# A change to a kernel

A Trainium2 kernel in raw Bass. Each change is traced through the code before it is run; then its result is given, and at the end why.

## The inputs

From the reference program:

~~~python
D_MODEL = 1024
BATCH = 1
SEQ = 2048
DEPTH = 1
CHUNK = 64
POOL_WIDTH = D_MODEL // 2
N_POOL_GROUPS = 4
POOL_GROUP = POOL_WIDTH // N_POOL_GROUPS
POOL_WINDOWS = (2, 4, 8, 16)
CONV_WIDTH = D_MODEL // 2
CONV_K = 3
N_BRANCHES = 2
N_EXPERTS = 64
TOP_K = 8
EXPERT_HIDDEN = 256
SHARED_HIDDEN = 256
ROUTED_SCALE = 2.5
ROW_BLOCK = 128
EPS = 1e-6
IN_COLS = POOL_WIDTH + 3 * CONV_WIDTH + N_BRANCHES * D_MODEL
kernel_name = "hybrid_pool_shortconv_moe_block"
_drawn_inputs = setup_inputs
def setup_inputs(seed: int = 0) -> dict:
    key = jax.random.key(seed)
    ks = jax.random.split(key, 24)
    f32 = jnp.float32
    nrm = lambda k, shape, fan_in: jax.random.normal(k, shape, f32) * (fan_in ** -0.5)
    d = D_MODEL
    return {
        "x": jax.random.normal(ks[0], (BATCH, SEQ, d), f32),
        "g_mix": 1.0 + 0.05 * jax.random.normal(ks[1], (d,), f32),
        "w_in": nrm(ks[2], (d, IN_COLS), d),
        "b_gate": 0.05 * jax.random.normal(ks[3], (N_BRANCHES * d,), f32),
        "w_pool_group": nrm(ks[4], (N_POOL_GROUPS, POOL_GROUP, POOL_GROUP), POOL_GROUP),
        "pool_scale": 1.0 + 0.1 * jax.random.normal(ks[5], (POOL_WIDTH,), f32),
        "w_pool_out": nrm(ks[6], (POOL_WIDTH, d), POOL_WIDTH),
        "conv_w": nrm(ks[7], (CONV_K, CONV_WIDTH), CONV_K),
        "w_conv_out": nrm(ks[8], (CONV_WIDTH, d), CONV_WIDTH),
        "w_o": nrm(ks[9], (d, d), d),
        "g_ffn": 1.0 + 0.05 * jax.random.normal(ks[10], (d,), f32),
        "w_router": nrm(ks[11], (d, N_EXPERTS), d),
        "router_bias": 0.01 * jax.random.normal(ks[12], (N_EXPERTS,), f32),
        "e_gate": nrm(ks[13], (N_EXPERTS, d, EXPERT_HIDDEN), d),
        "e_up": nrm(ks[14], (N_EXPERTS, d, EXPERT_HIDDEN), d),
        "e_down": nrm(ks[15], (N_EXPERTS, EXPERT_HIDDEN, d), EXPERT_HIDDEN),
        "s_gate": nrm(ks[16], (d, SHARED_HIDDEN), d),
        "s_up": nrm(ks[17], (d, SHARED_HIDDEN), d),
        "s_down": nrm(ks[18], (SHARED_HIDDEN, d), SHARED_HIDDEN),
        "g_final": 1.0 + 0.05 * jax.random.normal(ks[19], (d,), f32),
    }
def setup_inputs(seed=0):
    import zlib
    import numpy as np
    out = dict(_drawn_inputs(seed))
    spreads = {}
    factors = {}
    for name, (base, spread) in spreads.items():
        noise = np.random.default_rng([zlib.crc32(name.encode()), seed]).standard_normal(out[name].shape)
        drawn = base * np.exp(spread * noise) if base else spread * noise
        out[name] = __import__('jax').numpy.asarray(drawn.astype(out[name].dtype))
    for name, factor in factors.items():
        out[name] = (out[name] * factor).astype(out[name].dtype)
    return out
~~~

## The kernel

This version passes the check below. Parts that the changes do not touch are left out, as marked.

~~~python
from contextlib import ExitStack
from typing import NamedTuple
import numpy as np
import concourse.bass as bass
from concourse import mybir
F32 = mybir.dt.float32
F32R = mybir.dt.float32r
BF16 = mybir.dt.bfloat16
I32 = mybir.dt.int32
U32 = mybir.dt.uint32
ALU = mybir.AluOpType
ACT = mybir.ActivationFunctionType
AX = mybir.AxisListType
P = 128
D = 1024
S = 2048
KD = D // P
T = 512
NCH = S // T
TT = T // P
NT = S // P
# ... lines 22 to 24 left out
MT = D // P
UNITS = 48
MERGE0, BACK0 = 4 * G, 4 * G + 3 * MT
NE = 64
# ... lines 29 to 32 left out
SHARED_BLOCKS = S // P
FILL = TT
FIRST_FILL = SHARED_BLOCKS - TT
SHARED_TILES = [t for t in range(SHARED_BLOCKS) if not FIRST_FILL <= t < FIRST_FILL + FILL]
NSH = len(SHARED_TILES)
PLAIN_AFTER = (0, 2, 4, 6)
LATE = NSH - 3
AHEAD = 6
NBMAX = S * TOPK // P + 2 * NE - 8
NB = NBMAX + AHEAD
NBT = (NB + P - 1) // P
# ... lines 44 to 50 stand in the diff
PIECES = 6
def final_order():
    order = []
    for t, tile in enumerate(SHARED_TILES):
        order.append((tile, t))
        if t in PLAIN_AFTER:
            order.append((FIRST_FILL + PLAIN_AFTER.index(t), None))
    return order
FINAL = final_order()
POS = [f for f, (_, t) in enumerate(FINAL) if t is not None]
# ... lines 61 to 64 left out
class Handover(NamedTuple):
    rows: object
# ... lines 67 to 70 left out
def wait(eng, sem, value):
    if isinstance(value, int) and value <= 0:
        return
    eng.wait_ge(sem, value)
def carry(eng, marks):
    eng.sem_inc(marks[eng.engine.name], 1)
def ds1(i):
    return bass.ds(i, 1)
def inverse_root(nc, pool, dst, src, minus_half):
    nc.gpsimd.tensor_scalar(dst, src, EPS, None, ALU.add)
    pool.drain()
    return nc.gpsimd.tensor_tensor(dst, dst, minus_half[:, :], ALU.pow)
def build(nc, x, units, wgroup, pool_scale, conv_w, b_gate, g_mix, g_ffn, g_final, w_router,
# ... lines 84 to 89 stand in the diff
        def sem(name):
            return ctx.enter_context(nc.semaphore(name))
        marks = {n: sem(f"mark_{n}") for n in ("Pool", "PE", "DVE", "SP", "Activation")}
        table = ctx.enter_context(nc.sbuf_tensor("table", [1, 2 * NB + 2], I32))
        slots = Slots(ctx.enter_context(nc.sbuf_tensor("slot_quarters", [P, NBT * P, Q], I32)),
                      ctx.enter_context(nc.sbuf_tensor("slot_token", [P, NBT * P], F32)),
                      ctx.enter_context(nc.sbuf_tensor("slot_weight", [P, NBT * P], F32)))
        expert_raw = ctx.enter_context(nc.sbuf_tensor("expert_raw", [P, PIECES, D], F32))
        piece_in = [sem(f"piece_in{p}") for p in range(PIECES)]
        hand = Handover(ctx.enter_context(nc.sbuf_tensor("rows_home", [P, 2, D], F32)),
# ... lines 100 to 110 stand in the diff
    x_chunks = x.rearrange("(c i p) d -> c p i d", p=P, i=TT)
    h2_tiles = h2_dram.rearrange("(n p) d -> n p d", p=P)
    list_blocks = lists.rearrange("(b p) two -> b (p two)", p=P)
    with ExitStack() as ctx:
        def sb(name, shape, dt=F32):
            return ctx.enter_context(nc.sbuf_tensor(name, shape, dt))
        ident = sb("eye", [P, P])
        tri = sb("triangle", [P, P])
# ... lines 119 to 121 left out
        gmix = expert_raw[:, 4, :]
        gffn = hand.outs[:, 1, :]
        wr = sb("wr", [P, KD, NE])
# ... lines 125 to 128 left out
        icnt = expert_raw[:, 5, 0:G * HALO].rearrange("p (g t) -> p g t", g=G)
# ... lines 130 to 132 left out
        raw = hand.rows
        uh = [sb(f"uh{s}", [P, KD, P], F32R) for s in range(2)]
        ul = [sb(f"ul{s}", [P, KD, P], F32R) for s in range(2)]
        hh = sb("hh", [P, KD, T], F32R)
        hl = sb("hl", [P, KD, T], F32R)
# ... lines 138 to 143 left out
        xin = [expert_raw[:, s, :] for s in range(2)]
        siga, sigb, csb, pooled = (expert_raw[:, 2 + k // 2, k % 2 * T:(k % 2 + 1) * T]
                                   for k in range(4))
        x2 = sb("x2", [P, TT, D])
        h2 = hand.outs[:, 0, :]
        h2t = sb("h2t", [P, KD, P])
        junk = sb("junk", [P, D], BF16)
# ... lines 151 to 219 left out
        f_out = [x2[:, 0, :], x2[:, 1, :], h2, gffn]
        fx_raw = [raw[:, 0, :].rearrange("p (k t) -> p k t", k=KD), raw[:, 1, :].rearrange("p (k t) -> p k t", k=KD),
                  h2t[:, :, :], raw[:, 0, :].rearrange("p (k t) -> p k t", k=KD)]
# ... lines 223 to 249 left out
        unit_ready = sem("unit_ready")
        unit_done = sem("unit_done")
        x_in = [sem("x_in0"), sem("x_in1")]
# ... lines 253 to 258 stand in the diff
        x_turned = sem("x_turned")
        x_hi = sem("x_hi")
        x_split = sem("x_split")
# ... lines 262 to 281 left out
        y_normed = sem("y_normed")
        y_turned = sem("y_turned")
        y_copied = sem("y_copied")
# ... lines 285 to 336 left out
        def _(sp):
# ... lines 338 to 345 left out
            for i in range(TT - 1):
                sp.dma_start(x2[:, i:i + 1, :], x_chunks[0][:, i:i + 1, :]).then_inc(first_in[i], 16)
                if i == 0:
                    sp.dma_start(gmix[:, :], g_mix).then_inc(gmix_in, 16)
                    sp.dma_start(ident[:, :], ident_in).then_inc(ident_in_sb, 16)
            sp.dma_start(x2[:, TT - 1:TT, :], x_chunks[0][:, TT - 1:TT, :]).then_inc(res_in, 16)
            for k in range(2):
                sp.dma_start(raw[:, k, :], units[k]).then_inc(raw_in[k], 16)
# ... lines 354 to 382 left out
            for w in (4, 5):
                sp.dma_start(xin[w % 2], units[BACK0 + w]).then_inc(tail_in[w % 2], 16)
            load_residual(NCH - 1)
            load_units(NCH - 1, BACK0, BACK0 + 4)
            for w in (6, 7):
                sp.wait_ge(unit_ready, (NCH - 1) * UNITS + BACK0 + w - 3)
                sp.dma_start(raw[:, w % 2, :], units[BACK0 + w]).then_inc(raw_in[w % 2], 16)
            sp.wait_ge(unit_ready, (NCH - 1) * UNITS + BACK0 + 6)
            for p in range(PIECES):
                sp.dma_start(expert_raw[:, p, :], shared[:, p, :]).then_inc(shared_in[p], 16)
            sp.wait_ge(x2_added, NCH * 8 + 4)
            sp.dma_start(acc_chunks[NCH - 1], x2[:, :, :]).then_inc(acc_out, 16)
            for p in range(PIECES):
                sp.wait_ge(shared_ready, p + 1)
                sp.dma_start(expert_raw[:, p, :], experts[0][:, p, :]).then_inc(piece_in[p], 16)
# ... lines 398 to 404 left out
        def _(pool):
# ... lines 406 to 447 left out
            pool.dma_start(acc[S:S + P, :], h2[:, :]).then_inc(dram_set, 16)
# ... lines 449 to 451 left out
            while at < SHARED_LIST * ROWS:
                parts = min(P, (SHARED_LIST * ROWS - at) // P)
                rows = lists[at:at + parts * P, :].rearrange("(p r) two -> p r two", p=parts)
                last = at + parts * P == SHARED_LIST * ROWS
                pool.dma_start(rows, blank[0:parts, :, :]).then_inc(list_out if last else dram_set, 16)
# ... lines 457 to 459 left out
            for i in range(S // P + 1):
                if not FIRST_FILL <= i < FIRST_FILL + FILL:
                    pool.dma_start(acc_odd[i * P:(i + 1) * P, :], h2[:, :]).then_inc(dram_set, 16)
# ... lines 463 to 503 left out
            pool.wait_ge(list_out, 16 * TOPK * NT + 16)
# ... lines 505 to 514 left out
            pool.wait_ge(h2_out, 16 * NT + 16)
            pool.wait_ge(first_idx, 1)
            carry(pool, marks)
            for g in range(Q):
                nc.gpsimd.indirect_dma_start(
                    hand.rows[:, 0, g * DQ:(g + 1) * DQ], None, h2_quarters,
                    bass.IndirectOffsetOnAxis(ap=hand.index[0][:, g:g + 1], axis=0)
                    ).then_inc(hand.xs_in[0], 16)
            for f in range(2, FILL):
                pool.wait_ge(fill_y, f + 1)
                carry(pool, marks)
                pool.dma_start(acc_odd[(FIRST_FILL + f) * P:(FIRST_FILL + f + 1) * P, :], f_out[f]
                               ).then_inc(hand.y_out[f - 2], 16)
        @block.tensor
        def _(pe):
# ... lines 530 to 557 left out
            def turn_y(n):
                pe.wait_ge(y_normed, n + 1)
                pe.wait_ge(y_copied, n + 1)
# ... lines 561 to 565 left out
            def router(n, rows=h2t):
                pe.wait_ge(y_copied, n + 2)
# ... lines 568 to 772 left out
            for t in range(NBT):
                w = min(P, NB - t * P)
                pe.wait_ge(block_in[t], 16)
                nc.tensor.transpose(slot_tok[:, t * P:t * P + w], block_tok[0:w, t, :], ident[0:w, 0:w])
                last = nc.tensor.transpose(slot_wgt[:, t * P:t * P + w],
                                           block_list[0:w, t, :].bitcast(F32).rearrange(
                                               "b (p two) -> b p two", two=2)[:, :, 1], ident[0:w, 0:w])
# ... lines 780 to 782 left out
            for g in range(Q):
                last = nc.tensor.matmul(slot_spread[g], spread[:, g, :], slots.token[:, 0:NB],
# ... lines 785 to 790 left out
        def _(act):
            def copy(dst, src, **kw):
                return nc.scalar.activation(dst, src, ACT.Copy, **kw)
            def split_hi(u, k):
                s = k % 2
                if isinstance(u, int):
                    act.wait_ge(raw_in[s], 16 * (u // 2 + 1))
                wait(act, unit_done, u - 1)
                copy(uh[s][:, :, :].rearrange("p k n -> p (k n)"), raw[:, s, :]).then_inc(unit_hi, 1)
            def split_next(base, k):
                u = base + k + 2
                if not isinstance(u, int):
                    act.wait_ge(raw_in[k % 2], 8 * base + 16 * (k // 2 + 2))
                split_hi(u, k)
            def square(src, col, signal):
                act.drain()
                nc.scalar.activation(junk[:, :], src, ACT.Square, scale=float(D) ** -0.5,
                                     accum_out=mean[:, col]).then_inc(signal, 1)
            def x_high(n, tok):
                act.wait_ge(x_turned, n + 1)
                copy(hh[:, :, tok], ps_t8[:, :, :]).then_inc(x_hi, 1)
            def y_square(i, added, col=YCOL):
                act.wait_ge(x2_added, added)
                src = x2[:, i, :] if isinstance(i, int) else x2[:, ds1(i), :].rearrange(
                    "p a d -> p (a d)")
                carry(act, marks)
                square(src, slice(col, col + 1), y_mean)
# ... lines 818 to 829 stand in the diff
                nc.scalar.activation(sc[:, :], banks[2][:, 0:NE], ACT.Sigmoid).then_inc(scored, 1)
            def a_high(c, g):
                act.wait_ge(mixed_done, c * G + g + 1)
                copy(ah[:, g, :], ps_a[:, :], scale=pscale[:, g:g + 1]).then_inc(a_hi, 1)
            def front(c, before=None):
# ... lines 835 to 851 left out
                with act.Fori(0, MT // 2) as i:
                    if before is not None:
                        y_square(i, c * 8 + 4)
                    for d in range(2):
# ... lines 856 to 864 left out
                            split_hi(ub + (k + j + 2), k + j)
                        if before is not None and d == 0:
                            y_copy(i + before * TT)
# ... lines 868 to 873 stand in the diff
                with act.Fori(0, 2) as h:
                    for v in range(4):
                        ub = h * 4 + base
                        act.wait_ge(raw_in[v % 2], 8 * ub + 16 * (v // 2 + 2))
                        split_hi(ub + (v + 2), v)
                        if v % 2 == 0:
                            s = v // 2
                            x_high(h * 2 + ((c + 1) * TT + s), bass.ds(h * (2 * P) + s * P, P))
                            act.wait_ge(x_in[1 - s], h * 16 + ((c + 1) * (8 * TT) + 16 * (s - 1)))
                            carry(act, marks)
# ... lines 884 to 888 left out
            act.sem_inc(y_copied, 1)
            act.sem_inc(scored, 1)
            for i in range(TT):
                act.wait_ge(first_in[i] if i < TT - 1 else res_in, 16)
                carry(act, marks)
# ... lines 894 to 902 left out
            act.wait_ge(const_in, NCONST)
            copy(tri_flag[:, :], tri[:, :])
            copy(one_flag[:, :], ones[:, :])
# ... lines 906 to 911 stand in the diff
            front(0)
            back(0)
            with act.Fori(0, NCH - 2) as b:
# ... lines 915 to 931 left out
            def shared_high(p):
# ... lines 933 to 935 left out
                copy(sh_h[p], expert_raw[:, p, :].rearrange("p (a n) -> p a n", a=2)).then_inc(shared_hi, 1)
            def fill_high(f):
                act.wait_ge(y_copied, n + f + 2)
                act.wait_ge(half_done, 7 if f < 2 else 8)
                copy(fx_h[f], fx_raw[f]).then_inc(fill_hi, 1)
            def fill_sigmoid(f):
                act.wait_ge(fill_gated, f + 1)
                if f == 1:
                    act.wait_ge(logits_done, NT + 1)
                if f == 2:
                    act.wait_ge(fill_hid, 1)
                if f == 3:
                    act.wait_ge(dest_ready, NT + 1)
# ... lines 949 to 952 left out
            def fill_output(f):
                act.wait_ge(fill_down, f + 1)
                act.wait_ge(acc_out, 16 * NCH)
                carry(act, marks)
                for b in range(2):
                    last = copy(f_out[f][:, b * 512:(b + 1) * 512], f_y[f][b])
                last.then_inc(fill_y, 1)
# ... lines 960 to 966 stand in the diff
            tail_square(1)
            tail_copy(0)
            score(n)
# ... lines 970 to 995 left out
            act.wait_ge(h2_out, 16 * NT + 16)
# ... lines 997 to 999 left out
        def _(dve):
            V = nc.vector
            def split_lo(u, k):
                s = k % 2
                dve.wait_ge(unit_hi, u + 1)
                V.tensor_tensor(ul[s][:, :, :].rearrange("p k n -> p (k n)"), raw[:, s, :],
# ... lines 1006 to 1117 left out
            def place(n, dest=dest):
# ... lines 1119 to 1127 left out
                V.scalar_tensor_tensor(out=dest[:, :], in0=idxf[:, :], scalar=float(ROWS),
                                       in1=r8[:, :], op0=ALU.mult, op1=ALU.add).then_inc(dest_ready, 1)
# ... lines 1130 to 1244 left out
            def add_half(g):
# ... lines 1246 to 1248 left out
                V.tensor_tensor(part, part, sums[g % 4], ALU.add).then_inc(x2_added, 1)
            def tail_eps(q):
                col = slice(YTAIL + q, YTAIL + q + 1)
                dve.wait_ge(y_mean, n + q + 1)
                V.tensor_scalar(mean[:, col], mean[:, col], EPS, None, ALU.add).then_inc(y_eps, 1)
# ... lines 1254 to 1270 left out
            def fill_low(f):
                dve.wait_ge(fill_hi, f + 1)
                V.tensor_tensor(fx_l[f], fx_raw[f], fx_h[f], ALU.subtract).then_inc(fill_split, 1)
# ... lines 1274 to 1353 left out
            V.tensor_tensor(row_f, row_f, past, ALU.add)
# ... lines 1355 to 1360 left out
            V.tensor_copy(table[:, 0:NB], eid_ps)
            V.tensor_scalar(eid_f[:, :], eid_ps, 1.0, None, ALU.add)
            V.tensor_tensor(first_f[:, :], first_ps, iota_j[0:1, :], ALU.is_equal)
            V.tensor_scalar(over[0:1, :], eid_ps, NE - 0.5, None, ALU.is_lt)
            V.tensor_copy(table[:, 2 * NB:2 * NB + 1], first_ps[:, NB - 1:NB]).then_inc(tab_read, 1)
            dve.drain()
            V.tensor_tensor(first_f[:, :], first_f[:, :], over[0:1, :], ALU.mult)
            V.tensor_scalar(table[:, 2 * NB + 1:2 * NB + 2], table[:, 2 * NB:2 * NB + 1], 1, None,
                            ALU.logical_shift_right)
            dve.drain()
            V.tensor_tensor(table[:, NB:2 * NB], first_f[:, :], eid_f[:, :], ALU.mult)
            fill_hidden(3)
            V.tensor_copy(quarter[:, :], part_i[:, :])
            for g in range(Q):
                V.tensor_copy(spread[:, g, :].rearrange("p (q t) -> p q t", q=Q),
                              ident[:, None, g * (P // Q):(g + 1) * (P // Q)].to_broadcast([P, Q, P // Q]))
# ... lines 1377 to 1385 left out
            V.tensor_copy(slots.token[:, 0:NB], slot_tok).then_inc(tok_ready, 1)
            V.tensor_copy(slots.weight[:, 0:NB], slot_wgt)
            dve.wait_ge(tok_spread, 1)
            for s in range(2):
                for g in range(Q):
                    last = V.tensor_scalar(hand.index[s][:, g:g + 1], slot_spread[g][:, s:s + 1], float(Q),
                                           quarter[:, 0:1], ALU.mult, ALU.add)
                last.then_inc(first_idx, 1)
            for g in range(Q):
# ... lines 1395 to 1401 stand in the diff
    KP = KD // 2
    PQ = P // Q
    with ExitStack() as ctx:
        def sb(name, shape, dt=F32):
            return ctx.enter_context(nc.sbuf_tensor(name, shape, dt))
        ident = sb("eye2", [P, P])
        wh = sb("expert_hi", [P, 2 * PIECES, D], F32R)
        wl = sb("expert_lo", [P, 2 * PIECES, D], F32R)
        xs = [hand.rows[:, s, :] for s in range(2)]
        xt = [sb(f"xt{s}", [P, D]) for s in range(2)]
        xh = [sb(f"xh{s}", [P, KD, P], F32R) for s in range(2)]
        xl = [sb(f"xl{s}", [P, KD, P], F32R) for s in range(2)]
        sg = sb("sg", [P, H])
        hid = sb("hid", [P, H])
# ... lines 1416 to 1423 stand in the diff
        sidx = [sb(f"sidx{s}", [P, 1], I32) for s in range(2)]
        mean = sb("mean2", [P, 3])
        rstd = sb("rstd2", [P, 2])
# ... lines 1427 to 1429 left out
        ps_y = [ctx.enter_context(nc.psum_tensor(f"ps_y{s}", [P, D], F32)) for s in range(2)]
# ... lines 1431 to 1435 left out
        xs_in = hand.xs_in
        xs_turned = sem("xs_turned")
        xs_hi = sem("xs_hi")
        xs_split = sem("xs_split")
# ... lines 1440 to 1444 left out
        hid_split = sem("hid_split")
        down_done = sem("down_done")
        y_ready = sem("y_ready")
# ... lines 1448 to 1453 stand in the diff
        z_eps = sem("z_eps")
        z_mean = sem("z_mean")
        z_rstd = sem("z_rstd")
        z_normed = sem("z_normed")
        block = ctx.enter_context(nc.Block())
        def pairs(eng):
            return eng.value_load(table[0:1, 2 * NB + 1:2 * NB + 2], min_val=NE,
                                  max_val=NBMAX // 2)
        def expert_of(eng, j):
            at = slice(j, j + 1) if isinstance(j, int) else ds1(j)
            return eng.value_load(table[0:1, at], min_val=0, max_val=NE)
        def opened(eng, j):
            at = slice(j + NB, j + NB + 1) if isinstance(j, int) else bass.ds(j + NB, 1)
            return eng.value_load(table[0:1, at], min_val=0, max_val=NE)
        @block.sync
        def _(sp):
            def load_expert(e):
                for p in range(PIECES):
                    wait(sp, piece_ready, (e - 1) * PIECES + p + 1)
                    src = experts[e] if isinstance(e, int) else experts[ds1(e % (NE + 1))].rearrange(
                        "a p f d -> p (a f) d")
                    sp.dma_start(raw[:, p, :], src[:, p, :]).then_inc(piece_in[p], 16)
            sp.dma_start(ident[:, :], ident_in).then_inc(ident_ready, 16)
            load_expert(1)
            sp.dma_start(gfin[:, :], g_final).then_inc(gfin_in, 16)
# ... lines 1479 to 1485 left out
            for p in range(PIECES):
                sp.wait_ge(piece_in[p], 16 * (NE + 2))
            sp.wait_ge(piece_ready, (NE + 1) * PIECES)
            sp.wait_ge(y_out[0], n * 16 + 16)
            carry(sp, marks)
            def load_even(t):
                k = t % TILES
                if t >= TILES:
# ... lines 1494 to 1508 stand in the diff
            sp.dma_start(out_tiles[FINAL[NT - 2][0]], tile_acc[(NT - 2) % TILES][:, :]).then_inc(last_out, 16)
            for h in range(2):
                half = slice(h * (D // 2), (h + 1) * (D // 2))
                sp.wait_ge(z_normed, NT + h)
                sp.dma_start(out_tiles[FINAL[NT - 1][0]][:, half], tile_acc[(NT - 1) % TILES][:, half]
# ... lines 1514 to 1516 left out
        def _(pool):
            def gather(s, **bound):
                for g in range(Q):
                    nc.gpsimd.indirect_dma_start(
                        xs[s][:, g * DQ:(g + 1) * DQ], None, h2_quarters,
                        bass.IndirectOffsetOnAxis(ap=gidx[s][:, g:g + 1], axis=0), **bound
                        ).then_inc(xs_in[s], 16)
            def gather_routed(s):
                gather(s, bounds_check=S * Q - 1, oob_is_err=False)
            def scatter(s):
                nc.gpsimd.indirect_dma_start(
                    accs[s], bass.IndirectOffsetOnAxis(ap=sidx[s][:, 0:1], axis=0), y[s][:, :], None,
                    bounds_check=S - 1, oob_is_err=False, compute_op=ALU.add).then_inc(y_out[s], 16)
            nc.gpsimd.memset(minus_half[:, :], -0.5)
            gather(1)
            for j in range(2, 6):
                pool.wait_ge(idx_ready, j + 1)
                pool.wait_ge(xs_turned, j - 1)
                gather_routed(j % 2)
            n = pairs(pool)
            def add_rows(b, s, landed):
                pool.wait_ge(y_ready, b + 3)
                pool.wait_ge(y_out[s], landed)
                carry(pool, marks)
                scatter(s)
            def fetch_rows(j, s):
                pool.wait_ge(idx_ready, j + 1)
                pool.wait_ge(xs_turned, j - 1)
                carry(pool, marks)
# ... lines 1546 to 1555 left out
            def store(t):
# ... lines 1557 to 1559 left out
                pool.dma_start(out_tiles[FINAL[t][0]], tile_acc[k][:, :]).then_inc(tile_out[k], 16)
            pool.drain()
            for t in range(NT - 2):
                if FINAL[t][1] is None:
                    continue
                tile_root(t)
                plain = FINAL[t + 1][1] is None
# ... lines 1567 to 1571 left out
            tile_root(NT - 2)
            tile_root(NT - 1)
            for k in range(TILES):
                pool.wait_ge(tile_out[k], len(range(k, NT - 2, TILES)) * 16)
        @block.tensor
        def _(pe):
# ... lines 1578 to 1581 left out
            def piece(slot, p):
                if isinstance(slot, int):
                    return wh[:, slot * PIECES + p, :], wl[:, slot * PIECES + p, :]
                return tuple(w[:, ds1(slot * PIECES + p), :].rearrange("q a f -> q (a f)")
                             for w in (wh, wl))
            def gate_up(j, s, e):
                pe.wait_ge(xs_split, j + 1)
                wait(pe, hid_ready, j - 1)
                slot = e % 2
                for p in range(KP):
                    if p in (0, KP - 1) or isinstance(j, int) and j == 0:
                        ready = p + 1 if isinstance(j, int) and j == 0 or p else KP - 1
                        pe.wait_ge(piece_ready, e * PIECES + ready)
                    ph_, pl_ = piece(slot, p)
                    for b in range(2):
                        kd = 2 * p + b
                        last = three(ps_gu[s][:, :], xh[s][:, kd, :], xl[s][:, kd, :],
                                     ph_[:, b * 512:(b + 1) * 512], pl_[:, b * 512:(b + 1) * 512],
                                     kd == 0, kd == KD - 1)
                last.then_inc(gu_done, 1)
            def down(j, s, e, shared=None):
                pe.wait_ge(hid_split, j + 1)
# ... lines 1604 to 1610 stand in the diff
                    for b in range(2):
                        for kk in range(2):
                            ph_, pl_ = piece(slot, KP + kk)
                            last = three(ps_y[s][:, b * 512:(b + 1) * 512], hth[s][:, kk, :],
# ... lines 1615 to 1625 left out
            def turn_hidden(j):
                pe.wait_ge(hid_ready, j + 1)
                wait(pe, hid_split, j)
                for kk in range(2):
                    last = nc.tensor.transpose(ps_h[:, kk, :], hid[:, kk * P:(kk + 1) * P], ident[:, :])
# ... lines 1631 to 1646 left out
            for t in range(NSH):
                if t + 2 < NSH:
                    gate_up(n * 2 + (t + 2), t % 2, NE)
                if t + 1 < NSH:
# ... lines 1651 to 1653 left out
        def _(act):
            def copy(dst, src, **kw):
                return nc.scalar.activation(dst, src, ACT.Copy, **kw)
            def pieces_hi(e, lo, hi, j):
# ... lines 1658 to 1660 left out
                    act.wait_ge(down_done, j + 1)
                for p in range(lo, hi):
                    act.wait_ge(piece_in[p], (e + 1) * 16)
                    at = (e % 2) * PIECES + p
# ... lines 1665 to 1672 stand in the diff
                act.wait_ge(gu_done, j + 1)
                wait(act, hid_ready, j)
                nc.scalar.activation(sg[:, :], ps_gu[s][:, 0:H], ACT.Sigmoid).then_inc(gate_sig, 1)
# ... lines 1676 to 1679 left out
            def output(j, s, added):
                act.wait_ge(down_done, j + 2)
                act.wait_ge(y_out[s], added)
                copy(sidx[s][:, :], slots.token[:, ds1(j)])
                copy(y[s][:, :], ps_y[s][:, :], scale=slots.weight[:, ds1(j)]).then_inc(y_ready, 1)
            act.sem_inc(y_ready, 2)
            pieces_hi(0, 0, 1, 0)
            x_high(0, 0)
            pieces_hi(0, 1, PIECES, 0)
            x_high(1, 1)
            gate_sigmoid(0, 0)
            x_high(2, 0)
            pieces_hi(1, 0, 3, 0)
            n = pairs(act)
            def turn(j, s, added=None):
                gate_sigmoid(j, s)
                x_high(j + 2, s)
                before = opened(act, j - 1)
                with act.If(before > 0):
                    pieces_hi(before, 3, KP, j)
                hidden_high(j - 1, 1 - s)
                if added is not None:
                    output(j - 2, s, added)
                with act.If(before > 0):
                    pieces_hi(before, KP, PIECES, j - 1)
# ... lines 1705 to 1707 left out
            turn(1, 1)
            with act.Fori(0, n) as i:
                for d in (2, 3):
# ... lines 1711 to 1717 stand in the diff
                nc.scalar.activation(junk[:, :], tile_acc[k][:, :], ACT.Square, scale=float(D) ** -0.5,
                                     accum_out=mean[:, s:s + 1]).then_inc(z_mean, 1)
# ... lines 1720 to 1726 stand in the diff
                nc.scalar.activation(junk[:, half], tile_acc[t % TILES][:, half], ACT.Square,
# ... lines 1728 to 1749 stand in the diff
            square(NT - 2)
            for h in range(2):
                square_half(h)
        @block.vector
        def _(dve):
            V = nc.vector
            def pieces_lo(e, lo, hi):
                for p in range(lo, hi):
                    dve.wait_ge(piece_hi, e * PIECES + (p + 1))
                    at = (e % 2) * PIECES + p
                    h_, l_ = (w[:, at, :] if isinstance(at, int) else w[:, ds1(at), :].rearrange(
                        "q a f -> q (a f)") for w in (wh, wl))
                    V.tensor_tensor(l_, raw[:, p, :], h_, ALU.subtract).then_inc(piece_ready, 1)
            def x_turn(j, s, filled, signal=xs_in):
                dve.wait_ge(signal[s], filled)
                V.transpose(xt[s][:, :].rearrange("p (k g t) -> p g k t", k=KD, g=Q),
                            xs[s][:, :].rearrange("p (g k t) -> p g k t", g=Q, k=KD)).then_inc(xs_turned, 1)
            def x_index(j, s):
                at = slots.quarters[:, j, :] if isinstance(j, int) else slots.quarters[
                    :, ds1(j), :].rearrange("p a q -> p (a q)")
                V.tensor_copy(gidx[s][:, :], at).then_inc(idx_ready, 1)
            def x_low(j, s):
                dve.wait_ge(xs_hi, j + 1)
                V.tensor_tensor(xl[s][:, :, :].rearrange("p k t -> p (k t)"), xt[s][:, :],
                                xh[s][:, :, :].rearrange("p k t -> p (k t)"), ALU.subtract
                                ).then_inc(xs_split, 1)
# ... lines 1776 to 1787 left out
            x_turn(0, 0, 64)
# ... lines 1789 to 1792 left out
            x_turn(1, 1, 64)
# ... lines 1794 to 1796 left out
            x_turn(2, 0, 128)
# ... lines 1798 to 1800 left out
            x_turn(3, 1, 128)
# ... lines 1802 to 1805 left out
            with dve.Fori(0, n) as i:
                for d in (1, 2):
# ... lines 1808 to 1811 left out
                    before = opened(dve, j - 1)
                    with dve.If(before > 0):
                        pieces_lo(before, 3, KP)
                    hidden_low(j - 1, 1 - s)
                    x_turn(j + 3, 1 - s, i * 64 + (192 if d == 1 else 192))
                    x_index(j + 5, 1 - s)
                    with dve.If(before > 0):
                        pieces_lo(before, KP, PIECES)
                    e = opened(dve, j)
                    with dve.If(e > 0):
# ... lines 1822 to 1829 stand in the diff
                dve.wait_ge(down_done, n * 2 + (t + 2))
                V.tensor_tensor(tile_acc[k][:, :], tile_acc[k][:, :], ps_y[s][:, :], ALU.add
                                ).then_inc(z_added, 1)
            def add_half(h):
                t = NT - 1
                half = slice(h * (D // 2), (h + 1) * (D // 2))
                acc_half = tile_acc[t % TILES][:, half]
                dve.wait_ge(down_done, n * 2 + (NSH + 1 + h))
                V.tensor_tensor(acc_half, acc_half, ps_y[(NSH - 1) % 2][:, half], ALU.add).then_inc(z_added, 1)
            def add_eps(t):
                s = t % 2
                dve.wait_ge(z_mean, t + 1)
                V.tensor_scalar(mean[:, s:s + 1], mean[:, s:s + 1], EPS, None, ALU.add).then_inc(z_eps, 1)
            def scale(t, cols=slice(0, D)):
                s, k = t % 2, t % TILES
                dve.wait_ge(z_rstd, t + 1)
                V.scalar_tensor_tensor(out=tile_acc[k][:, cols], in0=tile_acc[k][:, cols],
                                       scalar=rstd[:, s:s + 1], in1=gfin[:, cols], op0=ALU.mult, op1=ALU.mult
                                       ).then_inc(z_normed, 1)
            for t in range(1, NSH):
                hidden(n * 2 + t, t % 2)
                plain = t - 3 in PLAIN_AFTER
                if 3 <= t <= LATE:
                    add_eps(POS[t - 3])
                    if plain:
                        add_eps(POS[t - 3] + 1)
# ... lines 1856 to 1866 stand in the diff
                    sum_tile(POS[t - 2])
# ... lines 1868 to 1874 stand in the diff
                        scale(POS[t - 3] + 1)
                if t == LATE:
                    sum_tile(POS[t - 1])
                if LATE <= t < NSH - 1:
                    add_eps(POS[t - 2])
                    scale(POS[t - 2])
            hidden_low(n * 2 + (NSH - 1), (NSH - 1) % 2)
            sum_tile(NT - 1)
            add_eps(NT - 3)
            add_shared(NSH - 2)
            scale(NT - 3)
            for h in range(2):
                add_half(h)
            add_eps(NT - 2)
            dve.wait_ge(z_mean, NT + 1)
            V.tensor_scalar(mean[:, 1:2], mean[:, 1:2], mean[:, 2:3], EPS, ALU.add, ALU.add
                            ).then_inc(z_eps, 1)
            scale(NT - 2)
            for h in range(2):
                scale(NT - 1, slice(h * (D // 2), (h + 1) * (D // 2)))
def lay_out(x, g_mix, w_in, b_gate, w_pool_group, pool_scale, w_pool_out, conv_w, w_conv_out, w_o,
            g_ffn, w_router, router_bias, e_gate, e_up, e_down, s_gate, s_up, s_down, g_final):
    a = {k: np.asarray(v) for k, v in locals().items()}
    rows = lambda v: np.ascontiguousarray(np.broadcast_to(v.reshape(1, -1), (P, v.size)))
# ... lines 1899 to 1903 left out
    units = []
    for q in range(G):
        units += [column(w_in, o[n] + q) for n in (0, 2, 3, 1)]
    for m in range(MT):
        units += [column(w_in, o[4] + m), column(w_in, o[5] + m),
                  np.concatenate([column(a["w_pool_out"], m), column(a["w_conv_out"], m)], axis=1)]
    wo = slices(a["w_o"])
    for h in range(2):
        for v in range(4):
            units.append(wo[:, 2 * v:2 * v + 2, h * 512:(h + 1) * 512])
    units = np.stack([u.reshape(P, D) for u in units])
# ... lines 1915 to 1919 left out
    experts = np.empty((NE + 1, P, PIECES, D), np.float32)
    experts[NE] = expert(a["s_gate"], a["s_up"], a["s_down"])
    for e in range(NE):
        experts[e] = expert(a["e_gate"][e], a["e_up"][e], a["e_down"][e])
    shared_gu = np.concatenate([slices(a["s_gate"]), slices(a["s_up"])], axis=2).reshape(P, KD // 2, D)
    shared = np.ascontiguousarray(np.concatenate([shared_gu, slices(a["s_down"])], axis=1))
# ... lines 1926 to 1960 left out
~~~

## The check

Each version is built for the chip and then run in the instruction-level simulator with its race detector on. The run must end, and the outputs must be finite and agree with the reference within bounds. A version can fail by a data race, a semaphore race, a deadlock, NaN or inf, wrong values, a read of memory that it has not written, or a refusal by the build. The simulator fills memory that was never written with NaN and refuses most reads of bytes that still belong to an earlier tile.

## Change 1, to the kernel above

~~~diff
--- before.py
+++ after.py
@@ -44,7 +44,8 @@
 LINE = 16
 Q = 4
 DQ = D // Q
-TILES = 5
+TILES = 7
+ODDS = 4
 ROWS = S
 LISTS = NE + 2
 SHARED_LIST = NE + 1
@@ -84,6 +85,7 @@
           router_bias, experts, shared, inv_count, ident, tri, iotas, out):
     acc = nc.dram_tensor("acc", [S + P, D], F32, kind="Internal").ap()
     h2_dram = nc.dram_tensor("h2_dram", [S + P, D], F32, kind="Internal").ap()
+    turned = nc.dram_tensor("turned", [FIRST_FILL + 1, D, P], F32, kind="Internal").ap()
     acc_odd = nc.dram_tensor("acc_odd", [S + P, D], F32, kind="Internal").ap()
     lists = nc.dram_tensor("lists", [LISTS * ROWS, 2], I32, kind="Internal").ap()
     with ExitStack() as ctx:
@@ -100,11 +102,11 @@
                         ctx.enter_context(nc.sbuf_tensor("outs_home", [P, 2, D], F32)),
                         [ctx.enter_context(nc.sbuf_tensor(f"gidx{s}", [P, Q], I32)) for s in range(2)],
                         [sem(f"xs_in{s}") for s in range(2)], [sem(f"y_out{s}") for s in range(2)])
-        route(nc, sem, marks, table, slots, hand, expert_raw, piece_in, experts, shared, acc, acc_odd, h2_dram, lists, x, units,
+        route(nc, sem, marks, table, slots, hand, expert_raw, piece_in, experts, shared, turned, acc, acc_odd, h2_dram, lists, x, units,
               wgroup, pool_scale, conv_w, b_gate, g_mix, g_ffn, w_router, router_bias, inv_count, ident, tri, iotas)
-        mixture(nc, sem, marks, table, slots, hand, expert_raw, piece_in, (acc, acc_odd), h2_dram, experts, ident,
+        mixture(nc, sem, marks, table, slots, hand, expert_raw, piece_in, (acc, acc_odd), turned, h2_dram, experts, ident,
                 g_final, out)
-def route(nc, sem, marks, table, slots, hand, expert_raw, piece_in, experts, shared, acc, acc_odd, h2_dram, lists, x, units,
+def route(nc, sem, marks, table, slots, hand, expert_raw, piece_in, experts, shared, turned, acc, acc_odd, h2_dram, lists, x, units,
           wgroup, pool_scale, conv_w, b_gate, g_mix, g_ffn, w_router, router_bias, inv_count, ident_in, tri_in, iotas):
     x_tiles = x.rearrange("(n p) d -> n p d", p=P)
     acc_chunks = acc[0:S, :].rearrange("(c i p) d -> c p i d", p=P, i=TT)
@@ -253,6 +255,7 @@
         res_in = sem("res_in")
         acc_out = sem("acc_out")
         h2_out = sem("h2_out")
+        turned_out = sem("turned_out")
         x_mean = sem("x_mean")
         x_rstd = sem("x_rstd")
         x_normed = sem("x_normed")
@@ -818,12 +821,19 @@
             def y_copy(n, rows=h2t):
                 act.wait_ge(y_turned, n + 1)
                 act.wait_ge(logits_done, n + 1)
+                if rows is h2t:
+                    act.wait_ge(turned_out, min(n, FIRST_FILL) * 16 + 16 if isinstance(n, int) else n * 16 + 16)
                 for b in range(2):
                     last = copy(rows[:, 4 * b:4 * b + 4, :], banks[b][:, :].rearrange("p (k t) -> p k t", k=4))
                 last.then_inc(y_copied, 1)
                 act.dma_start(h2_tiles[n] if isinstance(n, int) else
                               h2_tiles[ds1(n)].rearrange("a p d -> p (a d)"),
                               h2[:, :]).then_inc(h2_out, 16)
+            def store_turned(n):
+                act.wait_ge(y_copied, n + 2)
+                carry(act, marks)
+                act.dma_start(turned[ds1(n)].rearrange("o (k p) t -> p (o k) t", p=P), h2t[:, :, :]
+                              ).then_inc(turned_out, 16)
             def score(n):
                 act.wait_ge(logits_done, n + 2)
                 act.wait_ge(picked, n + 1)
@@ -868,6 +878,7 @@
                         act.wait_ge(raw_in[k % 2], 8 * ub + 16 * ((k + 2) // 2 + 2))
                         split_hi(ub + (k + 4), k + 2)
                         if before is not None and d == 0:
+                            store_turned(i + before * TT)
                             score(i + before * TT)
             def back(c):
                 base = c * UNITS + BACK0
@@ -906,6 +917,7 @@
             copy(wgh[:, :, :], wg[:, :, :]).then_inc(grp_hi, 1)
             act.wait_ge(rows_made, 1)
             act.dma_start(h2_dram[S:S + P, :], h2[:, :]).then_inc(h2_out, 16)
+            act.dma_start(turned[FIRST_FILL, 0:P, :], h2[:, 0:P]).then_inc(turned_out, 16)
             act.wait_ge(x_in[0], 16)
             carry(act, marks)
             square(xin[0][:, :], slice(TT, TT + 1), x_mean)
@@ -960,7 +972,7 @@
             def tail_copy(q):
                 if q == 3:
                     act.wait_ge(fill_split, 1)
-                y_copy(n + q, fx_raw[q])
+                y_copy(n + q, h2t if q == 2 else fx_raw[q])
             tail_square(0)
             shared_high(0)
             shared_high(1)
@@ -1395,7 +1407,7 @@
                 V.tensor_scalar(slots.quarters[:, 0:NB, g], slot_spread[g], float(Q), quarter[:, 0:1],
                                 ALU.mult, ALU.add)
             dve.drain()
-def mixture(nc, sem, marks, table, slots, hand, raw, piece_in, accs, h2_dram, experts, ident_in, g_final, out):
+def mixture(nc, sem, marks, table, slots, hand, raw, piece_in, accs, turned, h2_dram, experts, ident_in, g_final, out):
     acc_tiles = [a.rearrange("(n p) d -> n p d", p=P) for a in accs]
     out_tiles = out.rearrange("(n p) d -> n p d", p=P)
     h2_quarters = h2_dram.rearrange("r (q d) -> (r q) d", q=Q)
@@ -1416,8 +1428,8 @@
         hth = [sb(f"hth{s}", [P, 2, P], F32R) for s in range(2)]
         htl = [sb(f"htl{s}", [P, 2, P], F32R) for s in range(2)]
         y = [hand.outs[:, s, :] for s in range(2)]
-        tile_acc = [raw[:, 0, :], raw[:, 1, :], sb("acc_tile", [P, D]), y[0], y[1]]
-        tile_odd = [raw[:, 2 + k, :] for k in range(TILES - 1)] + [sb("odd_tile", [P, D])]
+        tile_acc = [raw[:, 0, :], raw[:, 1, :]] + [sb(f"acc_tile{k}", [P, D]) for k in range(3)] + [y[0], y[1]]
+        tile_odd = [raw[:, 2 + k, :] for k in range(ODDS)]
         gfin = sb("gfin", [P, D])
         junk = sb("junk2", [P, D], BF16)
         gidx = hand.index
@@ -1448,6 +1460,8 @@
         y_out = hand.y_out
         rows_in = [sem(f"rows_in{s}") for s in range(2)]
         tile_in = [sem(f"tile_in{k}") for k in range(TILES)]
+        odd_in = [sem(f"odd_in{k}") for k in range(ODDS)]
+        z_summed = sem("z_summed")
         tile_out = [sem(f"tile_out{k}") for k in range(TILES)]
         last_out = sem("last_out")
         z_added = sem("z_added")
@@ -1494,15 +1508,17 @@
                     sp.wait_ge(tile_out[k], t // TILES * 16)
                 sp.dma_start(tile_acc[k][:, :], acc_tiles[0][FINAL[t][0]]).then_inc(tile_in[k], 16)
             def load_odd(t):
-                k = t % TILES
-                sp.dma_start(tile_odd[k][:, :], acc_tiles[1][FINAL[t][0]]).then_inc(tile_in[k], 16)
-            for t in range(TILES - 1):
+                k = t % ODDS
+                if t >= ODDS:
+                    sp.wait_ge(z_summed, t - ODDS + 1)
+                sp.dma_start(tile_odd[k][:, :], acc_tiles[1][FINAL[t][0]]).then_inc(odd_in[k], 16)
+            for t in range(3):
                 load_even(t)
             sp.wait_ge(y_out[1], n * 16 + 16)
             carry(sp, marks)
-            for t in range(TILES - 1):
+            for t in range(3):
                 load_odd(t)
-            for t in range(TILES - 1, NT):
+            for t in range(3, NT):
                 load_even(t)
                 load_odd(t)
             sp.wait_ge(z_normed, NT - 1)
@@ -1604,7 +1620,7 @@
                 if shared is None or shared < 2:
                     pe.wait_ge(y_ready, j + 1)
                 else:
-                    pe.wait_ge(z_added, POS[shared - 2] + 1)
+                    pe.wait_ge(z_added, shared - 1)
                 pe.wait_ge(piece_ready, e * PIECES + PIECES)
                 slot = e % 2
                 if shared == NSH - 1:
@@ -1665,8 +1681,11 @@
                     dst = wh[:, at, :] if isinstance(at, int) else wh[:, ds1(at), :].rearrange(
                         "q a f -> q (a f)")
                     copy(dst, raw[:, p, :]).then_inc(piece_hi, 1)
-            def x_high(j, s):
-                act.wait_ge(xs_turned, j + 1)
+            def x_high(j, s, rows=None):
+                if rows is None:
+                    act.wait_ge(xs_turned, j + 1)
+                else:
+                    act.wait_ge(rows_in[s], rows)
                 wait(act, gu_done, j - 1)
                 copy(xh[s][:, :, :].rearrange("p k t -> p (k t)"), xt[s][:, :]).then_inc(xs_hi, 1)
             def gate_sigmoid(j, s):
@@ -1711,7 +1730,10 @@
                     turn(i * 2 + d, d % 2, i * 16 + 16)
             def square(t):
                 s, k = t % 2, t % TILES
-                act.wait_ge(z_added, t + 1)
+                if FINAL[t][1] is None:
+                    act.wait_ge(z_summed, t + 1)
+                else:
+                    act.wait_ge(z_added, FINAL[t][1] + 1)
                 wait(act, z_rstd, t - 1)
                 carry(act, marks)
                 act.drain()
@@ -1720,7 +1742,7 @@
             def square_half(h):
                 t = NT - 1
                 half = slice(h * (D // 2), (h + 1) * (D // 2))
-                act.wait_ge(z_added, NT + h)
+                act.wait_ge(z_added, NSH + h)
                 act.wait_ge(z_rstd, t - 1)
                 carry(act, marks)
                 act.drain()
@@ -1728,22 +1750,21 @@
                                      scale=float(D) ** -0.5, accum_out=mean[:, 1 + h:2 + h]).then_inc(z_mean, 1)
             def load_rows(t):
                 s = t % 2
-                act.wait_ge(xs_turned, n * 2 + (t - 1))
+                act.wait_ge(xs_split, n * 2 + (t - 1))
                 carry(act, marks)
                 for q in range(Q):
-                    act.dma_start(xs[s][q * PQ:(q + 1) * PQ, :].rearrange("p (g d) -> p g d", g=Q),
-                                  h2_dram[SHARED_TILES[t] * P:(SHARED_TILES[t] + 1) * P, q * DQ:(q + 1) * DQ].rearrange(
-                                      "(g p) d -> p g d", g=Q)).then_inc(rows_in[s], 16)
-            load_rows(AHEAD)
+                    act.dma_start(xt[s][q * PQ:(q + 1) * PQ, :].rearrange("r (k t) -> r k t", k=KD),
+                                  turned[SHARED_TILES[t], q * DQ:(q + 1) * DQ, :].rearrange(
+                                      "(k r) t -> r k t", r=PQ)).then_inc(rows_in[s], 16)
             for t in range(2, NSH):
                 gate_sigmoid(n * 2 + t, t % 2)
                 if t + 2 < NSH:
-                    x_high(n * 2 + (t + 2), t % 2)
+                    x_high(n * 2 + (t + 2), t % 2, (t + 2 - AHEAD) // 2 * 64 + 64 if t + 2 >= AHEAD else None)
                 hidden_high(n * 2 + (t - 1), (t - 1) % 2)
                 if t == NSH - 1:
                     hidden_high(n * 2 + t, t % 2)
-                if t + AHEAD - 1 < NSH:
-                    load_rows(t + AHEAD - 1)
+                if t + 4 < NSH:
+                    load_rows(t + 4)
                 square(POS[t - 2])
                 if t - 2 in PLAIN_AFTER:
                     square(POS[t - 2] + 1)
@@ -1822,8 +1843,10 @@
                         pieces_lo(e, 0, 3)
             def sum_tile(t):
                 k = t % TILES
-                dve.wait_ge(tile_in[k], (t // TILES + 1) * 32)
-                return V.tensor_tensor(tile_acc[k][:, :], tile_acc[k][:, :], tile_odd[k][:, :], ALU.add)
+                dve.wait_ge(tile_in[k], (t // TILES + 1) * 16)
+                dve.wait_ge(odd_in[t % ODDS], (t // ODDS + 1) * 16)
+                return V.tensor_tensor(tile_acc[k][:, :], tile_acc[k][:, :], tile_odd[t % ODDS], ALU.add
+                                       ).then_inc(z_summed, 1)
             def add_shared(t):
                 s, k = t % 2, POS[t] % TILES
                 dve.drain()
@@ -1856,11 +1879,8 @@
                 if t + 2 < NSH:
                     x_low(n * 2 + (t + 2), t % 2)
                 hidden_low(n * 2 + (t - 1), (t - 1) % 2)
-                if t + 3 < NSH:
-                    if t + 3 < AHEAD:
-                        x_turn(n * 2 + (t + 3), (t + 3) % 2, n * 64 + ((t + 3) // 2 + 1) * 64)
-                    else:
-                        x_turn(n * 2 + (t + 3), (t + 3) % 2, (t + 3 - AHEAD) // 2 * 64 + 64, rows_in)
+                if t + 3 < AHEAD:
+                    x_turn(n * 2 + (t + 3), (t + 3) % 2, n * 64 + ((t + 3) // 2 + 1) * 64)
                 if t > LATE:
                     sum_tile(POS[t - 1])
                 if 2 <= t <= LATE:
@@ -1868,7 +1888,7 @@
                 if t >= 2:
                     add_shared(t - 2)
                 if t - 2 in PLAIN_AFTER:
-                    sum_tile(POS[t - 2] + 1).then_inc(z_added, 1)
+                    sum_tile(POS[t - 2] + 1)
                 if 3 <= t <= LATE:
                     scale(POS[t - 3])
                     if plain:
~~~

### Trace

1. Hunks in order.
 - TILES goes 5→7, and ODDS=4 is new.
 - DRAM `turned` [FIRST_FILL+1, D, P] is new and is passed to `route` and `mixture`.
 - Semaphore `turned_out` is new.
 - `y_copy` gains a `turned_out` wait when `rows is h2t`.
 - `store_turned` (ACT DMA, h2t→turned) is new, called in `front` before `score`.
 - A dummy DMA h2[:, 0:P]→turned[FIRST_FILL, 0:P] gives the first +16.
 - `tail_copy(2)` names h2t explicitly.
 - `tile_acc` has 7 buffers (3 owned), `tile_odd` has 4 raw slices.
 - `odd_in`[4] and `z_summed` are new; loads are re-split.
 - PE down waits `z_added >= shared-1`.
 - `x_high` gains `rows`; `square` and `square_half` waits change.
 - `load_rows` writes xt from `turned` and waits `xs_split`.
 - `load_rows(AHEAD)` before the loop is removed; the in-loop call becomes t+4.
 - `sum_tile` waits and increments change; x_turn for t+3>=AHEAD is removed; the plain `sum_tile` no longer increments z_added.

2. Constants. SHARED_BLOCKS=16, TT=4, FIRST_FILL=12. SHARED_TILES = 0..11, NSH=12, LATE=9. FINAL: (0,0),(12,-),(1,1),(2,2),(13,-),(3,3),(4,4),(14,-),(5,5),(6,6),(15,-),(7,7)…(11,11). POS=[0,2,3,5,6,8,9,11,12,13,14,15]. `turned` has 13 planes, 0..12, and plane 12 is the dummy's.

3. Does store_turned stay inside planes 0..11? It is called in `front(c, before)` with n=i+before*TT. The MT//2=4 trips over three earlier chunks give n=0..11, consistent with `back(c)` for the last chunk being handled by the tail (`tail_square`, n+q). `turned[ds1(n)].rearrange("o (k p) t -> p (o k) t", p=P)` is [128,8,128], matching h2t [P,KD,P]. The last dim is contiguous, 512 B.

4. Is h2t overwritten while the DMA reads it? y_copy(n) waits `turned_out >= 16n+16`. The dummy gives 16 and stores 0..n-1 give 16n, so all earlier stores have landed. The tail calls y_copy with n=12+q; for q=2 (h2t) min(14,12)*16+16=208=16*13, the full total. The tail's q=0,1,3 use raw, and h2t is first rewritten at q=2. `fx_raw[2]` was `h2t[:, :, :]`, the same bytes; passing h2t makes the `is` test true. All completions are required at each wait, so no partial count is met.

5. Does store_turned see completed copies? y_copied begins with sem_inc 1, so y_copy(n) makes it n+2; store waits n+2. `carry` follows. Order inside `front`: d==0 runs y_copy at one point, then store_turned, then score. Score waits logits_done n+2, which PE reaches after router waits y_copied n+2. No cycle: the store waits only ACT's own increment. Next y_copy waits for a DMA that has been issued. h2t has other readers (router); y_copy still waits logits_done n+1.

6. Dummy: h2[:,0:P] is [128,128] and turned[12,0:P,:] is [128,128]. It sits after `rows_made`, beside the h2_dram store of the same h2. Its read of h2 must finish before h2 is rewritten. What guards that? The old guard was presumably h2_out>=16 before writing h2 (y normalisation, in omitted lines). The new DMA signals turned_out instead. The first h2 write is DVE/Pool's y norm of tile 0, in front(1) with before=0. It likely waits h2_out 16*n+16. Nothing printed makes the h2 writer wait turned_out: y_copy(0) waits turned_out>=16 on ACT, but y_copy(0) comes after y_turned, after y_normed(0), i.e. after h2 is written. So is h2's first write ordered after the dummy's read?

7. Follow that question. Are there indirect orders? Both dummy DMAs issue from ACT; completion of h2_dram's store says nothing about the later dummy, since the DMA page of the Trainium skill states that two DMAs are not ordered and completion is not FIFO per issuing engine. The write of h2 needs x2_added, y_mean, and so on, from ACT instructions far later, none of which wait the dummy. The Pool queue also reads h2 as zeros (`pool.dma_start(acc[S:S+P,:], h2[:, :])`, dram_set), which an omitted wait must cover. The only printed waits on turned_out are in y_copy, whose instance 0 follows the write. The omitted code is unchanged from a version without `turned_out`, so no omitted line can wait on it. Hence the dummy's h2 read is unordered with h2's first overwrite unless transitivity exists. Possible transitivity would need a wait that proves the dummy's completion, and the dummy itself counts only on turned_out.

8. Is h2 rewritten before y_copy(0)? `h2 = hand.outs[:,0,:]`; `y_copy` stores h2 to `h2_tiles[n]` in the same function, after y_turned. So h2 holds normalised tile n by then, which required the write before. PE transposes h2 into banks (y_turned). The write therefore precedes y_copy(0)'s wait. In real time it is much later, yet no semaphore orders it. A detector working from happens-before reports it; one that only checks overlap in time would not.

9. Could ACT's y_copy be run earlier with n=0? The wait is in the body after `y_turned >= n+1`. y_turned(0) needs y_normed>=1. So no.

10. Mixture capacity and aliasing. tile_odd uses raw 2..5, and tile_acc raw 0,1, three owned, y0, y1. Old owned: two tiles; new owned: three, +4 KiB per partition. The total cannot be formed. Loads of t=0..2 use raw0, raw1, owned0; odd 0..2 use raw2..4 after y_out[1]. y0,y1 (k=5,6) load only after both y_out waits. Good.

11. load_odd(t>=4) waits z_summed t-3: sum t-4 done. Does z_summed run in FINAL order? For t=2..9: sum POS[t-2], then the plain POS+1; at LATE=9 POS[7]=11 then POS[8]=12; t=10: sum POS[9]; t=11: POS[10]; then NT-1. Order 0..15 holds. odd_in[k] has one outstanding DMA at a time.

12. Is there a deadlock? load_even(7) waits tile_out[0]>=16, store of tile 0; z_summed for odd advances with DVE. sum(7) at t=6 needs load_even(7), preceded by odd(6), needing z_summed 3. Tile 0 is scaled at t=3. No cycle.

13. PE down for shared waits `z_added >= shared-1`, i.e. add_shared(0..shared-2), consistent with z_added now counting shared tiles only. square: FINAL[t][1]+1; square_half NSH+h: add_shared 0..10 gives 11, halves 12 and 13. Matches.

14. xt path: load_rows(t+4) at t=2 loads 6 into xt[0], waiting xs_split >= 2n+5, i.e. x_low(2n+4) done, which read xt[0] and followed x_high. At t=2 DVE does x_low(n*2+4). rows_in thresholds: 6→64, 7→64, 8→128. x_high(8) waits rows_in[0] 128. Row map: partition q*32+r, column k,t holds turned row q*256+k*32+r, matching x_turn's 32-block transpose of (g k t) slices. Visibility of `turned`: y_copy(14) waited 208 on ACT, which issues these loads.

15. Weighing. Everything in mixture closes. The remaining fault is the dummy's read of h2 against h2's first overwrite, with its completion counted only on `turned_out`, waited on after that overwrite. The risk left is that the omitted producer of h2 is held by something passing y_copy; none can be. A data race is forecast.

Verdict before the run: it fails with a data race (chance of passing: 30 in 100).

### Result

The version failed with a data race.

~~~text
RaceCondition: Single-core race (core 0)
WRITE(outs_home) without proper synchronization with prior op READ(outs_home) that updates turned_out to 16, but this WRITE only waited on turned_out >= 0. The prior op is SDMA packets on HWDGE queue of Activation (qActDynamicHW) engines 0,1,2,3,4,5,6,7,8,9,10,11,12,13,14,15 (#1 on engine 0).
Prior Instruction I-3843 : ACT DMACopy out=[dt.float32@turned_set+1572864:[[128, 128], [1, 128]]] in=[dt.float32@outs_home_set:[[2048, 128], [1, 128]]] queue=qActDynamicHW mode=Copy oob_is_err=True cce_op=AluOpType.bypass single_packet=False ant_dge_precooked=True  update:S[turned_out]+=16
Current Instruction I-5505 : DVE TensorScalarPtr out=[dt.float32@outs_home_set:[[2048, 128], [1, 1024]]] in=[dt.float32@x2_set:R[DVE_tmp_5510][[4096, 128], [1, 1024]], dt.float32@rstd_set+5:[[10, 128], [1, 1]], dt.float32@outs_home_set+1024:[[2048, 128], [1, 1024]]] op0=AluOpType.mult reverse0=False op1=AluOpType.mult reverse1=False apply_transpose=False is_tensor_scalar_addr=False is_scalar_tensor_tensor=True is_tensor_tensor_scan=False negate_second_output=False  update:S[y_normed]++1
~~~

## Trying a fix

Steps 6 to 8 found this: I-3843 is the dummy store reading `outs_home`, I-5505 DVE's first `h2` write, which has waited for `turned_out >= 0`. It must follow 16. ACT can wait in its prologue, before the `carry` and every `y_square` that leads to the write.

~~~diff
--- before.py
+++ after.py
@@ -920,4 +920,5 @@
             act.dma_start(turned[FIRST_FILL, 0:P, :], h2[:, 0:P]).then_inc(turned_out, 16)
             act.wait_ge(x_in[0], 16)
+            act.wait_ge(turned_out, 16)
             carry(act, marks)
             square(xin[0][:, :], slice(TT, TT + 1), x_mean)
~~~

The full 16 proves the dummy's read has ended, and the following `square` and later `y_mean` increments pass that order towards DVE's `h2` write. The DMA is issued before the wait, so no cycle arises, and no count or space changes. The risks are an order lost in left-out lines and a fault in the `xt` or tile rings of the mixture that the first race hid. Those rings close when recounted, so passing is likely. Chance of passing: 80 in 100.

The patched version passed the check.

The run confirms that full completion, taken by ACT before its later squares, orders the `h2` write; it ran in the simulator, not on a chip. The path from `y_mean` to that write crosses left-out lines, and that I-5505 is DVE's first `h2` write rests on them too. The patch cures the fault and keeps the change. It gives up overlap of the dummy with the first `square`; between `front(0)` and `back(0)` would likely serve as well.

## Why change 1 failed

The Trainium skill's DMA page gives a DMA's own completion semaphore, at its full count, as the sign that it is done. An earlier store's count, even from the same queue, does not cover a later one. Before the change the only printed ACT store of `h2` in this prologue counted on `h2_out`, for which the left-out writer likely waits.

On a chip the missing order is real. A late read would take tile 0's values into plane 12, which no printed load reads, since `SHARED_TILES` stops at 11; visible harm is therefore unlikely (not run).

The trace in hindsight. Steps 6 to 8 decided it, and their finding holds. The run of the failing version settles step 8's doubt about the detector: it objects although the write comes only after a long run of later instructions.

Step 14's thresholds were recounted: with `(t + 2 - AHEAD) // 2 * 64 + 64`, targets 6, 7 and 8 give 64, 64 and 128. Step 7 slips in giving `x2_added` to ACT instructions: its one printed increment is in `add_half`, on the Vector engine; the conclusion does not change.

Steps 6 and 7 rested partly on left-out lines for the old `h2_out` guard ("presumably"). Step 15's finding that the mixture closes agrees with the patched version, which passed with no change there.

To carry over. When a change adds a DMA that reads a buffer rewritten later and counts its completion on a new semaphore, check that the buffer's next writer is ordered after that read, as by a wait, directly or through others, for that semaphore at the full count; a wait met only after the write, or an earlier DMA's completion on the same queue, does not order it.
